# A change to a kernel

A Trainium2 kernel in raw Bass for eight cores. Each change is traced through the code before it is run; then its result is given, and at the end why.

## The inputs

From the reference program:

~~~python
D_MODEL = 1024
BATCH = 2
SEQ = 8192
DEPTH = 1
POOL_WIDTH = D_MODEL // 2
POOL_WINDOWS = (2, 4, 8, 16)
POOL_GROUPS = len(POOL_WINDOWS)
POOL_GROUP_WIDTH = POOL_WIDTH // POOL_GROUPS
HEAD_DIM = 64
N_Q_HEADS = (D_MODEL // 2) // HEAD_DIM
N_KV_HEADS = 2
GQA_GROUP = N_Q_HEADS // N_KV_HEADS
ATTN_WIDTH = N_Q_HEADS * HEAD_DIM
KV_WIDTH = N_KV_HEADS * HEAD_DIM
WINDOW = 128
BLOCK = 128
ROPE_THETA = 10000.0
N_BRANCHES = 2
RMS_EPS = 1e-5
IN_WIDTHS = (POOL_WIDTH, POOL_WIDTH, ATTN_WIDTH, KV_WIDTH, KV_WIDTH, ATTN_WIDTH, N_BRANCHES * D_MODEL)
IN_COLS = int(sum(IN_WIDTHS))
SPLIT_POINTS = [int(v) for v in np.cumsum(IN_WIDTHS)[:-1]]
def setup_inputs(seed: int = 0) -> dict:
    key = jax.random.key(seed)
    ks = jax.random.split(key, 11)
    f32 = jnp.float32
    x = jax.random.normal(ks[0], (BATCH, SEQ, D_MODEL), f32)
    norm_gain = 1.0 + 0.02 * jax.random.normal(ks[1], (DEPTH, D_MODEL), f32)
    w_in = jax.random.normal(ks[2], (DEPTH, D_MODEL, IN_COLS), f32) * D_MODEL ** -0.5
    pool_w = jax.random.normal(ks[3], (DEPTH, POOL_GROUPS, POOL_GROUP_WIDTH, POOL_GROUP_WIDTH), f32) * POOL_GROUP_WIDTH ** -0.5
    pool_scale = 1.0 + 0.1 * jax.random.normal(ks[4], (DEPTH, POOL_WIDTH), f32)
    attn_sinks = 0.5 * jax.random.normal(ks[5], (DEPTH, N_Q_HEADS), f32)
    w_branch_pool = jax.random.normal(ks[6], (DEPTH, POOL_WIDTH, D_MODEL), f32) * POOL_WIDTH ** -0.5
    w_branch_attn = jax.random.normal(ks[7], (DEPTH, ATTN_WIDTH, D_MODEL), f32) * ATTN_WIDTH ** -0.5
    w_out = jax.random.normal(ks[8], (DEPTH, D_MODEL, D_MODEL), f32) * D_MODEL ** -0.5
    final_gain = 1.0 + 0.02 * jax.random.normal(ks[9], (D_MODEL,), f32)
    return {"x": x, "norm_gain": norm_gain, "w_in": w_in, "pool_w": pool_w,
            "pool_scale": pool_scale, "attn_sinks": attn_sinks,
            "w_branch_pool": w_branch_pool, "w_branch_attn": w_branch_attn,
            "w_out": w_out, "final_gain": final_gain}
~~~

## The kernel

This version passes the check below. Parts that the changes do not touch are left out, as marked.

~~~python
import contextlib
import numpy as np
import concourse.bass as bass
import concourse.mybir as mybir
from concourse.bass_utils import run_bass_kernel_spmd
F32 = mybir.dt.float32
BF16 = mybir.dt.bfloat16
AF = mybir.ActivationFunctionType
ALU = mybir.AluOpType
NCORES = 8
D = 1024
SEQ = 8192
T = 2048
W = 512
NS = T // W
NT = 4
IN_COLS = 4352
RMS_EPS = 1e-5
# ... lines 19 to 24 stand in the diff
        self.nth = {}
        self.bank = {}
        self.held = {}
        self.count = {}
        self.free = list(range(8))
        self.holder = {}
    def add(self, *st):
        n = self.count.get(st[0], 0) + 1
        self.count[st[0]] = n
        self.nth[st] = n
        self.steps.append(st)
        return st
# ... lines 37 to 43 left out
        self.bank[st] = b
# ... lines 45 to 47 left out
    def two(self, *st):
        best = None
        for p in (0, 2, 4, 6):
            if p in self.free and p + 1 in self.free:
                age = max(self.free.index(p), self.free.index(p + 1)) + (100 if p >= 4 else 0)
                if best is None or age < best[0]:
                    best = (age, p)
        p = best[1]
        self.bank[st] = p
        self.held[st] = []
        for b in (p, p + 1):
            self.free.remove(b)
            if b in self.holder and self.holder[b] not in self.held[st]:
                self.held[st].append(self.holder[b])
            self.holder[b] = st
        return self.add(*st)
    def give(self, st):
        b = self.bank[st]
        self.free.append(b)
        if st[0] in ("S", "PV", "O"):
            self.free.append(b + 1)
def make_plan():
# ... lines 70 to 125 stand in the diff
        pl.add("PW", s, g)
    def b(s):
        pend = False
        pfin = None
        chunk("Z", s, 0)
        pz(s, 0)
        yield
        for t in range(NT):
            pl.give(pl.two("S", s, t, 0))
            if t > 0:
                chunk("Z", s, t)
            if pend:
                chunk("FT", s, t - 1)
            if pfin is not None:
                pl.add("PF", s, pfin)
                pfin = None
            yield
            pl.give(pl.two("S", s, t, 1))
            if t > 0:
                pz(s, t)
            yield ("qfree" if t == 3 else None)
            pv = pl.two("PV", s, t, 0)
            if t < 3:
                chunk("PU", s, t + 1)
                pfin = t + 1
            yield
            pl.add("PV1", s, t)
            pl.add("FD", s, t)
            pl.give(pv)
            pend = True
            yield
        yield
        chunk("FT", s, 3)
        yield
    def m(s):
        for oc in range(8):
# ... lines 162 to 167 left out
            bp = pl.one("BP", s, oc)
            ba = pl.one("BA", s, oc)
# ... lines 170 to 186 left out
    def chain(*gs):
        for g in gs:
            yield from g
    def drive(gens, ahead=None, on_qfree=None):
        gens = [g if isinstance(g, tuple) else (g, 1) for g in gens]
        while gens:
            for ent in list(gens):
                for _ in range(ent[1]):
                    try:
                        said = next(ent[0])
                    except StopIteration:
                        gens.remove(ent)
                        break
                    if said == "pf" and ahead is not None:
# ... lines 201 to 214 stand in the diff
            drive([b(s + 1), m(s)], ga)
            drive([chain(ga, a2(s + 2)), o(s)])
        else:
            drive([b(s + 1), (chain(m(s), o(s)), 2)])
    drive([m(NS - 1)])
    drive([o(NS - 1)])
    return pl
def build_program():
# ... lines 223 to 225 left out
    x_c = din("x_c", [T, D])
    x_h = din("x_h", [128, D])
    w_in_d = din("w_in_l", [128, 8, IN_COLS])
    puT_d = din("w_puT_l", [128, 4, D])
    w_bp_d = din("w_bp_l", [128, 4, D])
    w_ba_d = din("w_ba_l", [128, 4, D])
    w_out_d = din("w_out_l", [128, 8, D])
    pw_d = din("pool_w_l", [128, 4, 128])
    cst_d = din("cst", [128, NCST])
    fg_d = din("fg_b", [128, D])
    cos_d = din("cosT", [128, 128 + T])
    sin_d = din("sinT", [128, 128 + T])
    msk_d = din("masks", [128, 512])
    id_d = din("ident", [128, 128])
    out_c = nc.dram_tensor("out_c", [T, D], F32, kind="ExternalOutput").ap()
    pl = make_plan()
    nth, held, bankof = pl.nth, pl.held, pl.bank
    es = contextlib.ExitStack()
    def sb(name, shape, dt):
        return es.enter_context(nc.sbuf_tensor("sb_" + name, list(shape), dt))
    sems = {}
    def sem(name):
        if name not in sems:
            sems[name] = es.enter_context(nc.semaphore("s_" + name))
        return sems[name]
    with es:
        w_in = sb("w_in", [128, 8, IN_COLS], BF16)
        w_bp = sb("w_bp", [128, 4, D], BF16)
        w_ba = sb("w_ba", [128, 4, D], BF16)
        w_out = sb("w_out", [128, 8, D], BF16)
        puT = w_out[:, 0:4, :]
        pw = w_out[:, 4, 0:512].rearrange("p (g c) -> p g c", g=4)
        cst = sb("cst", [128, NCST], F32)
        fg = sb("fg", [128, D], F32)
        msk = sb("msk", [128, 512], BF16)
        idb = sb("idb", [128, 128], BF16)
        esink = sb("esink", [128, 8], F32)
        psc = sb("psc", [128, 4], F32)
        xa = [sb(f"xa{i}", [128, D], F32) for i in range(2)]
        xs = [sb(f"xs{i}", [128, D], BF16) for i in range(2)]
        hT = [sb(f"hT{i}", [128, 8, W], BF16) for i in range(2)]
        qf = sb("qkf", [128, W], F32)
        tf = sb("t2", [128, W], F32)
        cs = sb("cs", [128, W], F32)
        sn = sb("sn", [128, W], F32)
# ... lines 271 to 273 left out
        sz = sb("sz", [128, 512], F32)
        PT = [sb(f"PT{i}", [128, 2, 4, 128], BF16) for i in range(2)]
        go = [sb(f"go{i}", [128, 512], BF16) for i in range(2)]
        goT = [sb(f"goT{i}", [128, 4, W], BF16) for i in range(2)]
        pu = sb("pu", [128, 16 + W], F32)
        pA = sb("pA", [128, 16 + W], F32)
        pB = sb("pB", [128, 16 + W], F32)
        csh, snh = pA[:, 0:128], pB[:, 0:128]
        hist = sb("hist", [128, 4, 16], F32)
        pooled = sb("pooled", [128, W], F32)
        spz = sb("spz", [128, W], F32)
        gpT = [sb(f"gpT{i}", [128, 4, W], BF16) for i in range(2)]
        sg0 = sb("sg0", [128, W], F32)
# ... lines 287 to 299 stand in the diff
            return ps[:, i * 512:(i + 1) * 512].bitcast(BF16)
# ... lines 301 to 319 stand in the diff
                continue
            if st[0] == "LR":
                stores[i] += 1
                out_no[st] = stores[i]
# ... lines 324 to 329 stand in the diff
            return tile_no(s, t) % 9
        stat = {}
        for st in pl.steps:
            if st[0] in ("SQ", "O1"):
                stat[st] = len(stat)
        def fresh(seen, name, v):
            if seen.get(name, 0) >= v:
                return False
            seen[name] = v
            return True
# ... lines 340 to 369 stand in the diff
                    e.dma_start(out=dst, in_=src, max_dma_last_dim=4096).then_inc(sem("w_" + name), 16)
# ... lines 371 to 377 stand in the diff
                    e.wait_ge(sem("pool_ms"), j + 1)
                    e.tensor_tensor(out=st_rs[:, c:c + 1], in0=st_ms[:, c:c + 1],
# ... lines 380 to 405 stand in the diff
                        n = 16 + W
                        e.wait_ge(sem("act_pu"), nth[st])
                        if s == 0:
                            e.wait_ge(sem("dve_hist"), nth[("HP", HALO, g)])
# ... lines 410 to 412 left out
                        e.tensor_copy(out=hist[:, g, :], in_=pu[:, W:W + 16]).then_inc(sem("pool_hist"), 1)
                        if npu > 2:
                            e.wait_ge(sem("dve_pooled"), nth[("PF", s, g)] - 1)
                        else:
                            e.wait_ge(sem("dve_rope"), nth[("QK", HALO, 4)])
                        e.tensor_tensor(out=pA[:, 1:n], in0=pu[:, 1:n], in1=pu[:, 0:n - 1],
                                        op=ALU.add).then_inc(sem("pool_add"), 1)
# ... lines 420 to 437 left out
                    elif k == "OE":
                        i = xslot[("LR",) + st[1:]]
                        r0 = s * W + st[2] * 128
                        e.wait_ge(sem("dve_y"), nth[st])
                        e.dma_start(out=out_c[r0:r0 + 128, :], in_=xbuf[i][:, :]).then_inc(sem(f"out{i}"), 16)
# ... lines 443 to 445 left out
            def _(e):
                seen = {}
                def bank_free(st):
                    for h in held[st]:
                        if fresh(seen, FREES[h[0]], nth[h]):
                            e.wait_ge(sem(FREES[h[0]]), nth[h])
                def fm_chunk(st, c0, wname, n=W):
                    s = st[1]
                    last = 3 if s != HALO else 0
# ... lines 455 to 463 stand in the diff
                    for kc in range(8):
                        mm = e.matmul(bank(bankof[st], n), lhsT=w_in[:, kc, c0:c0 + 128], rhs=hT[s % 2][:, kc, 0:n],
                                      start=(kc == 0), stop=(kc == 7))
                    return mm
                def tm_chunk(st, c0, n, wname):
                    s, t = st[1], st[2]
                    if fresh(seen, "dve_hT", nth[("TR", s, t)]):
                        e.wait_ge(sem("dve_hT"), nth[("TR", s, t)])
                    if fresh(seen, "w_" + wname, 16):
                        e.wait_ge(sem("w_" + wname), 16)
                    bank_free(st)
                    for kc in range(8):
                        mm = e.matmul(bank(bankof[st], n), lhsT=hT[s % 2][:, kc, t * 128:(t + 1) * 128],
                                      rhs=w_in[:, kc, c0:c0 + n], start=(kc == 0), stop=(kc == 7))
                    return mm
                e.wait_ge(sem("dve_id"), 1)
# ... lines 480 to 487 stand in the diff
                            mm = e.transpose(out=tp[:, kc * 128:(kc + 1) * 128], in_=xs[i][:, kc * 128:(kc + 1) * 128],
                                             identity=idb[:, :])
                        mm.then_inc(sem("pe_hT"), 1)
                    elif k == "V":
                        tm_chunk(st, C_V, 128, "kv").then_inc(sem("pe_v"), 1)
                    elif k == "QK":
                        if st[2] == 4:
                            fm_chunk(st, C_K, "kv", 128 if s == HALO else W).then_inc(sem("pe_qk"), 1)
                        else:
                            fm_chunk(st, C_Q + st[2] * 128, "q").then_inc(sem("pe_qk"), 1)
                    elif k == "HP":
                        fm_chunk(st, C_PU + st[2] * 128, None, 128).then_inc(sem("pe_hp"), 1)
                    elif k == "PU":
# ... lines 501 to 507 stand in the diff
                                e.wait_ge(sem(name), 16)
                        bank_free(st)
# ... lines 510 to 516 stand in the diff
                        t, g = st[2], st[3]
                        if fresh(seen, "dve_rope", nth[("QK", s, 3)]):
                            e.wait_ge(sem("dve_rope"), nth[("QK", s, 3)])
                        bank_free(st)
                        rq = qT[:, :, t * 128:(t + 1) * 128]
                        for kb in range(2):
                            sl = (tile_no(s, t) - 1 + kb) % 9
                            mm = e.matmul(bank(bankof[st] + kb).rearrange("p (j q) -> p j q", j=4),
                                          lhsT=kZ[g][:, sl * 128:(sl + 1) * 128], rhs=rq,
                                          start=True, stop=True)
                        mm.then_inc(sem("pe_s"), 1)
                    elif k in ("PV", "PV1"):
# ... lines 529 to 531 left out
                        e.wait_ge(sem("dve_mask"), nth[("S", s, t, g)])
                        if fresh(seen, "act_v", nth[("V", s, t)]):
                            e.wait_ge(sem("act_v"), nth[("V", s, t)])
                        if k == "PV":
                            bank_free(st)
                        for j in range(4):
                            for kb in range(2):
                                sl = (tile_no(s, t) - 1 + kb) % 9
                                mm = e.matmul(ps[:, oa * 512 + j * 65:oa * 512 + j * 65 + 65], lhsT=PT[g][:, kb, j, :],
                                              rhs=vA[:, sl, g, :], start=(kb == 0), stop=(kb == 1))
                        mm.then_inc(sem("pe_pv"), 1)
                    elif k == "FT":
                        t = st[2]
                        e.wait_ge(sem("dve_go"), nth[("FD", s, t)])
                        bank_free(st)
                        tp = bank_bf(bankof[st])
                        for c in range(4):
                            mm = e.transpose(out=tp[:, c * 128:(c + 1) * 128], in_=go[t % 2][:, c * 128:(c + 1) * 128],
# ... lines 550 to 552 left out
                        fm_chunk(st, C_G0 + st[2] * 128, "g0").then_inc(sem("pe_g0"), 1)
                    elif k == "G1":
                        fm_chunk(st, C_G1 + st[2] * 128, "g1").then_inc(sem("pe_g1"), 1)
                    elif k == "BP":
# ... lines 557 to 560 left out
                            e.wait_ge(sem("w_bp"), 16)
                        bank_free(st)
                        for kc in range(4):
                            mm = e.matmul(bank(bankof[st]), lhsT=w_bp[:, kc, oc * 128:(oc + 1) * 128],
                                          rhs=gpT[s % 2][:, kc, :], start=(kc == 0), stop=(kc == 3))
                        mm.then_inc(sem("pe_bp"), 1)
                    elif k == "BA":
                        oc = st[2]
                        if fresh(seen, "act_goT", nth[("FT", s, 3)]):
                            e.wait_ge(sem("act_goT"), nth[("FT", s, 3)])
                        if fresh(seen, "w_ba", 16):
                            e.wait_ge(sem("w_ba"), 16)
                        bank_free(st)
                        for kc in range(4):
                            mm = e.matmul(bank(bankof[st]), lhsT=w_ba[:, kc, oc * 128:(oc + 1) * 128],
                                          rhs=goT[s % 2][:, kc, :], start=(kc == 0), stop=(kc == 3))
                        mm.then_inc(sem("pe_ba"), 1)
                    elif k in ("O0", "O1"):
# ... lines 579 to 587 left out
                        elif half == 0:
                            parts = [(h, kc) for h in range(2) for kc in range(7)]
                        else:
                            parts = [(h, 7) for h in range(2)]
                        for h, kc in parts:
                            if fresh(seen, "pool_m", nth[("BA", s, kc)]):
                                e.wait_ge(sem("pool_m"), nth[("BA", s, kc)])
                            mm = e.matmul(bank(y + h), lhsT=mT[:, kc, t * 128:(t + 1) * 128],
                                          rhs=w_out[:, kc, h * 512:(h + 1) * 512], start=(kc == 0), stop=(kc == 7))
                        if half == 1:
# ... lines 598 to 605 stand in the diff
                        x = ("LX",) + st[1:]
# ... lines 607 to 636 stand in the diff
                                     func=AF.Copy).then_inc(sem("act_v"), 1)
                    elif k == "FA":
                        e.wait_ge(sem("pe_fa"), nth[st])
                        e.activation(out=w_in[:, st[2], C_PU:C_PU + 512], in_=bank(bankof[st]),
                                     func=AF.Copy).then_inc(sem("act_fold"), 1)
                    elif k == "PU":
# ... lines 643 to 645 left out
                        e.activation(out=pu[:, 16:16 + W], in_=bank(bankof[st]), func=AF.Copy).then_inc(sem("act_pu"), 1)
                    elif k == "PZ":
                        e.wait_ge(sem("pe_pz"), nth[st])
                        if nth[st] > 1:
                            e.wait_ge(sem("dve_gp"), nth[st] - 1)
                        e.activation(out=spz[:, :], in_=bank(bankof[st]), func=AF.Tanh, scale=0.5).then_inc(sem("act_spz"), 1)
                    elif k == "Z":
# ... lines 653 to 658 stand in the diff
                        e.wait_ge(sem("pe_s"), nth[st])
                        e.activation(out=PT[g][:, :, :, :].rearrange("p a j q -> p (a j q)"), in_=pair(bankof[st]),
                                     func=AF.Exp, scale=0.125).then_inc(sem("act_exp"), 1)
                    elif k == "FT":
                        t = st[2]
                        e.wait_ge(sem("pe_goT"), nth[st])
                        e.activation(out=goT[s % 2][:, :, t * 128:(t + 1) * 128],
                                     in_=bank_bf(bankof[st])[:, 0:512].rearrange("p (c q) -> p c q", c=4),
                                     func=AF.Copy, scale=0.5).then_inc(sem("act_goT"), 1)
                    elif k == "G0":
# ... lines 669 to 671 left out
                        if s > 0 and st[2] == 0:
                            e.wait_ge(sem("act_so"), NT * s)
                        e.activation(out=sg0[:, :], in_=bank(bankof[st]), func=AF.Tanh, scale=0.5).then_inc(sem("act_g0"), 1)
                    elif k == "G1":
                        e.wait_ge(sem("pe_g1"), nth[st])
                        if nth[st] > 1:
                            e.wait_ge(sem("pool_m"), nth[st] - 1)
                        e.activation(out=sg1[:, :], in_=bank(bankof[st]), func=AF.Tanh, scale=0.5).then_inc(sem("act_g1"), 1)
                    elif k == "O1":
# ... lines 681 to 691 stand in the diff
                for g in range(2):
# ... lines 693 to 708 stand in the diff
                            e.wait_ge(sem("pe_g1"), nth[("G1", s - 2, 7)])
                        if s == 1 and t == 0:
                            e.wait_ge(sem("pe_hp"), 4)
                        e.tensor_tensor(out=hT[s % 2][:, :, t * 128:(t + 1) * 128],
                                        in0=bank_bf(bankof[st]).rearrange("p (k t) -> p k t", k=8), in1=gain_b,
                                        op=ALU.mult).then_inc(sem("dve_hT"), 1)
                    elif k == "QK":
                        n = 128 if s == HALO else W
                        c_, s_ = (csh, snh) if s == HALO else (cs, sn)
                        if s == HALO:
                            e.wait_ge(sem("csh"), 16)
                            e.wait_ge(sem("snh"), 16)
                        elif st[2] == 4:
                            e.wait_ge(sem("cs"), 16 * (s + 1))
                            e.wait_ge(sem("sn"), 16 * (s + 1))
                        e.wait_ge(sem("pe_qk"), nth[st])
# ... lines 725 to 731 stand in the diff
                                        op=ALU.mult).then_inc(sem("dve_sin"), 1)
                        e.tensor_tensor(out=tf[64:128, 0:n], in0=src[0:64, :], in1=s_[0:64, 0:n],
# ... lines 734 to 739 stand in the diff
                        e.wait_ge(sem("dve_cos"), nth[st])
                        if st[2] != 4:
                            e.tensor_tensor(out=qT[:, st[2], :], in0=qf[:, 0:n], in1=tf[:, 0:n],
                                            op=ALU.add).then_inc(sem("dve_rope"), 1)
                        else:
                            k0 = kslot(s, 0) * 128
                            for r in range(0, 128, 32):
                                if r == 96:
                                    e.wait_ge(sem("dve_kpart"), 3 * (s + 2))
# ... lines 749 to 758 stand in the diff
                                      in_=bank(bankof[st], 128)[:, 112:128]).then_inc(sem("dve_hist"), 1)
                    elif k == "PF":
                        g = st[2]
# ... lines 762 to 771 left out
                        else:
                            op.then_inc(sem("dve_edge"), 1)
                            ic = cst[:, CS_INVC + g * 16:CS_INVC + (g + 1) * 16]
                            e.tensor_tensor(out=oth[:, 0:16], in0=cur[:, 16:32], in1=ic,
                                            op=ALU.mult).then_inc(sem("dve_edge"), 1)
# ... lines 777 to 779 left out
                    elif k == "PZ":
                        e.wait_ge(sem("act_spz"), nth[st])
                        e.scalar_tensor_tensor(out=spz[:, :], in0=spz[:, :], scalar=1.0, in1=bank(bankof[st]),
                                               op0=ALU.add, op1=ALU.mult).then_inc(sem("dve_spz"), 1)
                    elif k == "PW":
                        g = st[2]
                        e.wait_ge(sem("dve_pooled"), nth[("PF", s, g)])
                        e.wait_ge(sem("dve_spz"), nth[st])
# ... lines 788 to 791 left out
                        e.scalar_tensor_tensor(out=gpT[s % 2][:, g, :], in0=pooled[:, :], scalar=psc[:, g:g + 1],
                                               in1=spz[:, :], op0=ALU.mult, op1=ALU.mult).then_inc(sem("dve_gp"), 1)
                    elif k == "Z":
                        e.wait_ge(sem("act_sz"), nth[st])
                        e.scalar_tensor_tensor(out=sz[:, :], in0=sz[:, :], scalar=1.0, in1=bank(bankof[st]),
                                               op0=ALU.add, op1=ALU.mult).then_inc(sem("dve_sz"), 1)
                    elif k == "S":
                        t, g = st[2], st[3]
                        m0 = 256 if (s == 0 and t == 0) else 0
# ... lines 801 to 810 stand in the diff
                        e.tensor_tensor(out=den[:, :].rearrange("p (g j) -> p g j", g=2), in0=O[:, :, :, 64],
                                        in1=esink[:, :].rearrange("p (g j) -> p g j", g=2),
                                        op=ALU.add).then_inc(sem("dve_den"), 1)
                        e.wait_ge(sem("dve_den"), nth[st])
                        e.reciprocal(out=rden[:, :], in_=den[:, :]).then_inc(sem("dve_rden"), 1)
                        e.wait_ge(sem("dve_rden"), nth[st])
                        e.wait_ge(sem("dve_sz"), nth[("Z", s, t)])
                        rb = rden[:, :].rearrange("p (g j) -> p g j", g=2).unsqueeze(3).to_broadcast([128, 2, 4, 64])
                        z4 = sz[:, :].rearrange("p (g j d) -> p g j d", g=2, j=4)
                        e.tensor_tensor(out=z4, in0=z4, in1=rb, op=ALU.mult).then_inc(sem("dve_szr"), 1)
# ... lines 821 to 823 left out
                        e.tensor_tensor(out=go[t % 2][:, :].rearrange("p (g j d) -> p g j d", g=2, j=4),
                                        in0=O[:, :, :, 0:64], in1=z4, op=ALU.mult).then_inc(sem("dve_go"), 1)
                    elif k == "BA":
# ... lines 827 to 829 left out
                        e.scalar_tensor_tensor(out=sg0[:, :], in0=sg0[:, :], scalar=1.0, in1=bank(bankof[("BP", s, oc)]),
                                               op0=ALU.add, op1=ALU.mult).then_inc(sem("dve_bp"), 1)
                        e.wait_ge(sem("pe_ba"), nth[st])
                        e.wait_ge(sem("act_g1"), nth[st])
                        e.scalar_tensor_tensor(out=sg1[:, :], in0=sg1[:, :], scalar=1.0, in1=bank(bankof[st]),
                                               op0=ALU.add, op1=ALU.mult).then_inc(sem("dve_ba"), 1)
                    elif k == "O1":
# ... lines 837 to 839 left out
                        e.wait_ge(sem(f"x{i}"), 16 * xload[x])
                        e.scalar_tensor_tensor(out=xbuf[i][:, :], in0=pair(bankof[("O",) + st[1:]]), scalar=0.5,
                                               in1=xbuf[i][:, :], op0=ALU.mult,
                                               op1=ALU.add).then_inc(sem("dve_res"), 1)
                    elif k == "OE":
                        i = xslot[("LR",) + st[1:]]
                        j = stat[("O1",) + st[1:]]
# ... lines 847 to 853 stand in the diff
    f32 = np.float32
    halves = lambda a, b: np.concatenate([h * 64 + d + np.arange(32) for d in (0, 32) for h in (a, b)])
    perm = np.concatenate([
# ... lines 857 to 859 left out
    kmaj = lambda w, kc: np.ascontiguousarray(w.reshape(kc, 128, w.shape[1]).transpose(1, 0, 2))
# ... lines 861 to 876 left out
    for c in range(NCORES):
# ... lines 878 to 888 left out
        cst = np.zeros((128, NCST), f32)
# ... lines 890 to 912 left out
~~~

## The check

Each version is built for the chip and then run in the instruction-level simulator with its race detector on. The run must end, and the outputs must be finite and agree with the reference within bounds. A version can fail by a data race, a semaphore race, a deadlock, NaN or inf, wrong values, a read of memory that it has not written, or a refusal by the build. The simulator fills memory that was never written with NaN and refuses most reads of bytes that still belong to an earlier tile.

## Change 1, to the kernel above

~~~diff
--- before.py
+++ after.py
@@ -19,6 +19,7 @@
 C_K, C_V, C_PU, C_Q, C_Z, C_PZ, C_G0, C_G1 = 0, 128, 256, 768, 1280, 1792, 2304, 3328
 CS_GAIN, CS_PSC, CS_SINK, CS_INVC, CS_NEGH, NCST = 0, 8, 12, 20, 84, 85
 HALO = -1
+NST = 8
 class Plan:
     def __init__(self):
         self.steps = []
@@ -70,56 +71,89 @@
     pl = Plan()
     def chunk(*st):
         pl.give(pl.one(*st))
-    def norm_tile(s, t):
-        chunk("TR", s, t)
     def a1(s):
-        head = s <= 1
         for t in range(2):
             pl.add("LX", s, t)
             pl.add("SQ", s, t)
-        if head:
-            for t in (2, 3):
-                pl.add("LX", s, t)
-                pl.add("SQ", s, t)
         pl.add("CP", s, 0)
         pl.add("CP", s, 1)
         yield
         pl.add("LT", s)
         for t in range(NT):
-            norm_tile(s, t)
-            if t + 2 < NT and not head:
+            chunk("TR", s, t)
+            if t + 2 < NT:
                 pl.add("LX", s, t + 2)
                 pl.add("SQ", s, t + 2)
-            if s > 0 and 0 < t < 3:
+            if 0 < t < 3:
                 chunk("V", s, t - 1)
             if t + 2 < NT:
                 pl.add("CP", s, t + 2)
             yield
-        if s == 0:
-            chunk("QK", HALO, 4)
-            chunk("V", HALO, 0)
-            for kc in range(8):
-                chunk("FA" if kc % 2 == 0 else "FB", 0, kc)
-            for g in range(4):
-                chunk("HP", HALO, g)
-            for t in range(NT):
-                chunk("V", 0, t)
-            yield
-        else:
-            chunk("V", s, 2)
-            yield
+        chunk("V", s, 2)
+        yield
         chunk("QK", s, 4)
-        if s > 0:
-            chunk("V", s, 3)
+        chunk("V", s, 3)
         yield
         yield
     def a2(s):
         for c in range(4):
             chunk("QK", s, c)
-            yield ("pf" if (s == 0 and c == 1) else None)
+            yield
         yield
         chunk("PU", s, 0)
         pl.add("PF", s, 0)
+        yield
+    def head():
+        for t in range(NT):
+            pl.add("SQ", 0, t)
+            pl.add("CPV", 0, t)
+            if t > 0:
+                chunk("TR", 0, t - 1)
+            if t > 1:
+                chunk("V", 0, t - 2)
+        pl.add("SQ", HALO, 0)
+        pl.add("CPV", HALO, 0)
+        chunk("TR", 0, 3)
+        chunk("V", 0, 2)
+        chunk("QK", 0, 4)
+        chunk("TR", HALO, 0)
+        chunk("V", 0, 3)
+        chunk("QK", HALO, 4)
+        chunk("V", HALO, 0)
+        for c in range(4):
+            chunk("QK", 0, c)
+        for kc in range(8):
+            chunk("FA", 0, kc)
+        for g in range(4):
+            chunk("HP", HALO, g)
+        chunk("PU", 0, 0)
+        pl.add("PF", 0, 0)
+    def b0():
+        for t in range(NT):
+            pl.give(pl.two("S", 0, t, 0))
+            chunk("Z", 0, t)
+            if t > 0:
+                chunk("FT", 0, t - 1)
+                if t > 1:
+                    pl.add("PF", 0, t - 1)
+            yield
+            pl.give(pl.two("S", 0, t, 1))
+            if t > 0:
+                pz(0, t - 1)
+                chunk("PU", 0, t)
+                if t == 1:
+                    pl.add("WOUT")
+            yield ("qfree" if t == 3 else None)
+            pv = pl.two("PV", 0, t, 0)
+            yield
+            pl.add("PV1", 0, t)
+            pl.add("FD", 0, t)
+            pl.give(pv)
+            yield
+        chunk("FT", 0, 3)
+        pl.add("PF", 0, 3)
+        yield
+        pz(0, 3)
         yield
     def pz(s, g):
         chunk("PZ", s, g)
@@ -201,14 +235,11 @@
                         next(ahead)
                     if said == "qfree" and on_qfree is not None:
                         gens.append((on_qfree, 1))
-    pl.add("SQ", HALO, 0)
-    pl.add("CP", HALO, 0)
-    norm_tile(HALO, 0)
-    pl.add("WMID")
-    g1 = a1(1)
-    drive([chain(a1(0), a2(0))], g1)
-    pl.add("WLATE")
-    drive([b(0), g1], on_qfree=a2(1))
+    head()
+    gb = b0()
+    for _ in range(4):
+        next(gb)
+    drive([gb, a1(1)], on_qfree=a2(1))
     for s in range(NS - 1):
         if s + 2 < NS:
             ga = a1(s + 2)
@@ -287,13 +318,14 @@
         sg1 = sb("sg1", [128, W], F32)
         mT = sb("mT", [128, 8, W], BF16)
         ro = [sb(f"ro{i}", [128, D], F32) for i in range(2)]
-        st_ss = sb("st_ss", [128, 4], F32)
-        st_ms = sb("st_ms", [128, 4], F32)
-        st_rs = sb("st_rs", [128, 4], F32)
+        st_ss = sb("st_ss", [128, NST], F32)
+        st_ms = sb("st_ms", [128, NST], F32)
+        st_rs = sb("st_rs", [128, NST], F32)
         den = sb("den", [128, 8], F32)
         rden = sb("rden", [128, 8], F32)
         ps = es.enter_context(nc.psum_tensor("ps", [128, 8 * 512], F32))
-        xbuf = [xa[0], xa[1], ro[0], ro[1]]
+        xhalo = mT[:, 0:4, :].rearrange("p k t -> p (k t)").bitcast(F32)
+        xbuf = [xa[0], xa[1], ro[0], ro[1], xhalo]
         def bank(i, n=512):
             return ps[:, i * 512:i * 512 + n]
         def bank_bf(i):
@@ -301,19 +333,18 @@
         def pair(i):
             return ps[:, i * 512:(i + 2) * 512]
         FREES = {"TR": "dve_hT", "V": "act_v", "QK": "dve_cos", "HP": "dve_hist", "PU": "act_pu",
-                 "PZ": "dve_spz", "FA": "act_fold", "FB": "dve_fold", "Z": "dve_sz", "S": "act_exp", "PV": "dve_go", "FT": "act_goT",
+                 "PZ": "dve_spz", "FA": "act_fold", "Z": "dve_sz", "S": "act_exp", "PV": "dve_go", "FT": "act_goT",
                  "G0": "act_g0", "G1": "act_g1", "BP": "dve_bp", "BA": "dve_ba", "O": "dve_res"}
-        xslot, xload, xprev = {("LX", HALO, 0): 0}, {("LX", HALO, 0): 1}, {}
-        loads, last = [1, 0, 0, 0], [("LX", HALO, 0), None, None, None]
+        xslot = {("LX", HALO, 0): 4, **{("LX", 0, t): t for t in range(NT)}}
+        xload = {st: 1 for st in xslot}
+        xprev = {}
+        loads, last = [1, 1, 1, 1], [("LX", 0, t) for t in range(NT)]
         stores, out_no = [0, 0, 0, 0], {}
-        na = 1
+        na = 0
         for st in pl.steps:
             if st[0] == "LX":
-                if st[1] <= 1:
-                    i = (1, 2, 3, 0)[st[2]]
-                else:
-                    i = na % 2
-                    na += 1
+                i = st[2] if st[1] == 1 else na % 2
+                na += st[1] > 1
             elif st[0] == "LR":
                 i = (2, 3, 0, 1)[st[2]] if st[1] >= 2 else 2 + st[2] % 2
             else:
@@ -324,6 +355,10 @@
             loads[i] += 1
             xslot[st], xload[st], xprev[st] = i, loads[i], last[i]
             last[i] = st
+        xs_no = {}
+        for st in pl.steps:
+            if st[0] == "TR":
+                xs_no[st[1:]] = len(xs_no)
         def tile_no(s, t):
             return 0 if s == HALO else 1 + NT * s + t
         def kslot(s, t):
@@ -340,30 +375,42 @@
         with nc.Block() as block:
             @block.sync
             def _(e):
-                e.dma_start(out=xa[0][:, :], in_=x_h[:, :]).then_inc(sem("x0"), 16)
+                def load_x(st):
+                    s, i = st[1], xslot[st]
+                    r0 = s * W + st[2] * 128
+                    src = x_h[:, :] if s == HALO else x_c[r0:r0 + 128, :]
+                    e.dma_start(out=xbuf[i][:, :], in_=src).then_inc(sem(f"x{i}"), 16)
+                def tables(s):
+                    c0 = 128 + s * W
+                    e.dma_start(out=cs[:, :], in_=cos_d[:, c0:c0 + W]).then_inc(sem("cs"), 16)
+                    e.dma_start(out=sn[:, :], in_=sin_d[:, c0:c0 + W]).then_inc(sem("sn"), 16)
+                load_x(("LX", 0, 0))
                 e.dma_start(out=cst[:, :], in_=cst_d[:, :]).then_inc(sem("cst"), 16)
                 e.dma_start(out=qf[:, 0:128], in_=id_d[:, :]).then_inc(sem("id"), 16)
-                e.dma_start(out=tf[:, 0:512], in_=msk_d[:, :]).then_inc(sem("msk"), 16)
+                for t in range(1, NT):
+                    load_x(("LX", 0, t))
+                tables(0)
+                load_x(("LX", HALO, 0))
                 e.dma_start(out=csh, in_=cos_d[:, 0:128]).then_inc(sem("csh"), 16)
                 e.dma_start(out=snh, in_=sin_d[:, 0:128]).then_inc(sem("snh"), 16)
+                e.dma_start(out=sz[:, :], in_=msk_d[:, :]).then_inc(sem("msk"), 16)
+                e.wait_ge(sem("w_z"), 16)
                 for st in pl.steps:
                     k, s = st[0], (st[1] if len(st) > 1 else None)
                     if k in ("LX", "LR"):
                         i, was = xslot[st], xprev[st]
-                        if was is not None and was[0] == "LX":
+                        if was[0] == "LX" and was[1] == 0:
+                            e.wait_ge(sem("dve_xs"), nth[("CPV",) + was[1:]])
+                        elif was[0] == "LX":
                             e.wait_ge(sem("act_xs"), nth[("CP",) + was[1:]])
-                        elif was is not None:
+                        else:
                             e.wait_ge(sem(f"out{i}"), 16 * out_no[was])
-                        r0 = s * W + st[2] * 128
-                        e.dma_start(out=xbuf[i][:, :], in_=x_c[r0:r0 + 128, :]).then_inc(sem(f"x{i}"), 16)
+                        load_x(st)
+                        if st == ("LX", 1, 3):
+                            e.dma_start(out=fg[:, :], in_=fg_d[:, :]).then_inc(sem("fg"), 16)
                     elif k == "LT":
-                        if s > 0:
-                            e.wait_ge(sem("dve_rope"), nth[("QK", s - 1, 3)])
-                        c0 = 128 + s * W
-                        e.dma_start(out=cs[:, :], in_=cos_d[:, c0:c0 + W]).then_inc(sem("cs"), 16)
-                        e.dma_start(out=sn[:, :], in_=sin_d[:, c0:c0 + W]).then_inc(sem("sn"), 16)
-                    elif k == "WLATE":
-                        e.dma_start(out=fg[:, :], in_=fg_d[:, :]).then_inc(sem("fg"), 16)
+                        e.wait_ge(sem("dve_rope"), nth[("QK", s - 1, 3)])
+                        tables(s)
             @block.gpsimd
             def _(e):
                 def wload(dst, src, name):
@@ -371,7 +418,7 @@
                 def wcols(c0, n, name):
                     wload(w_in[:, :, c0:c0 + n], w_in_d[:, :, c0:c0 + n], name)
                 def rstd(j, name, v):
-                    c = j % 4
+                    c = j % NST
                     e.wait_ge(sem(name), v)
                     e.tensor_scalar(out=st_ms[:, c:c + 1], in0=st_ss[:, c:c + 1], scalar1=1.0 / D, scalar2=RMS_EPS,
                                     op0=ALU.mult, op1=ALU.add).then_inc(sem("pool_ms"), 1)
@@ -380,26 +427,28 @@
                                     in1=cst[:, CS_NEGH:CS_NEGH + 1], op=ALU.pow).then_inc(sem("pool_rstd"), 1)
                 adds = 0
                 npu = 0
+                e.memset(den[:, :], 0.0).then_inc(sem("pool_zero"), 1)
                 e.memset(vA[:, :, :, :], 1.0).then_inc(sem("pool_ones"), 1)
-                wcols(C_K, 256, "kv")
-                wload(pw, pw_d[:, :, :], "pw")
-                wload(puT, puT_d[:, :, :], "puT")
-                wcols(C_Q, 512, "q")
-                wcols(C_Z, 512, "z")
                 e.wait_ge(sem("cst"), 16)
                 for st in pl.steps:
                     k, s = st[0], (st[1] if len(st) > 1 else None)
                     if k == "SQ":
                         rstd(stat[st], "act_ss", nth[st])
-                    elif k == "WMID":
-                        wcols(C_PZ, 512, "pz")
-                    elif k == "WLATE":
-                        wload(w_bp[:, :, :], w_bp_d[:, :, :], "bp")
-                        wload(w_ba[:, :, :], w_ba_d[:, :, :], "ba")
-                        wcols(C_G0, 1024, "g0")
-                        wcols(C_G1, 1024, "g1")
-                        e.wait_ge(sem("pe_fa"), 4)
-                        e.wait_ge(sem("pe_fb"), 4)
+                        if st == ("SQ", 0, 2):
+                            wcols(C_K, 256, "kv")
+                        elif st == ("SQ", 0, 3):
+                            wcols(C_Q, 512, "q")
+                        elif st == ("SQ", HALO, 0):
+                            wload(pw, pw_d[:, :, :], "pw")
+                            wload(puT, puT_d[:, :, :], "puT")
+                            wcols(C_Z, 512, "z")
+                            wcols(C_PZ, 512, "pz")
+                            wload(w_bp[:, :, :], w_bp_d[:, :, :], "bp")
+                            wload(w_ba[:, :, :], w_ba_d[:, :, :], "ba")
+                            wcols(C_G0, 1024, "g0")
+                            wcols(C_G1, 1024, "g1")
+                    elif k == "WOUT":
+                        e.wait_ge(sem("pe_fa"), 8)
                         wload(w_out[:, :, :], w_out_d[:, :, :], "out")
                     elif k == "PU":
                         g = st[2]
@@ -455,9 +504,8 @@
                     if fresh(seen, "dve_hT", nth[("TR", s, last)]):
                         e.wait_ge(sem("dve_hT"), nth[("TR", s, last)])
                     if wname is None:
-                        for name in ("act_fold", "dve_fold"):
-                            if fresh(seen, name, 4):
-                                e.wait_ge(sem(name), 4)
+                        if fresh(seen, "act_fold", 8):
+                            e.wait_ge(sem("act_fold"), 8)
                     elif fresh(seen, "w_" + wname, 16):
                         e.wait_ge(sem("w_" + wname), 16)
                     bank_free(st)
@@ -480,8 +528,11 @@
                 for st in pl.steps:
                     k, s = st[0], (st[1] if len(st) > 1 else None)
                     if k == "TR":
-                        i = tile_no(s, st[2]) % 2
-                        e.wait_ge(sem("act_xs"), nth[("CP",) + st[1:]])
+                        i = xs_no[st[1:]] % 2
+                        if s <= 0:
+                            e.wait_ge(sem("dve_xs"), nth[("CPV",) + st[1:]])
+                        else:
+                            e.wait_ge(sem("act_xs"), nth[("CP",) + st[1:]])
                         bank_free(st)
                         tp = bank_bf(bankof[st])
                         for kc in range(8):
@@ -501,7 +552,7 @@
                         fm_chunk(st, C_PU + st[2] * 128, None).then_inc(sem("pe_pu"), 1)
                     elif k == "PZ":
                         fm_chunk(st, C_PZ + st[2] * 128, "pz").then_inc(sem("pe_pz"), 1)
-                    elif k in ("FA", "FB"):
+                    elif k == "FA":
                         kc = st[2]
                         for name in ("w_pw", "w_puT"):
                             if fresh(seen, name, 16):
@@ -510,7 +561,7 @@
                         for g in range(4):
                             mm = e.matmul(bank(bankof[st])[:, g * 128:(g + 1) * 128], lhsT=puT[:, g, kc * 128:(kc + 1) * 128],
                                           rhs=pw[:, g, :], start=True, stop=True)
-                        mm.then_inc(sem("pe_fa" if k == "FA" else "pe_fb"), 1)
+                        mm.then_inc(sem("pe_fa"), 1)
                     elif k == "Z":
                         tm_chunk(st, C_Z, 512, "z").then_inc(sem("pe_z"), 1)
                     elif k == "S":
@@ -598,8 +649,8 @@
                             mm.then_inc(sem("pe_o"), 1)
             @block.scalar
             def _(e):
-                e.wait_ge(sem("cst"), 16)
-                e.activation(out=esink[:, :], in_=cst[:, CS_SINK:CS_SINK + 8], func=AF.Exp).then_inc(sem("act_esink"), 1)
+                e.wait_ge(sem("pool_zero"), 1)
+                e.activation(out=rden[:, :], in_=den[:, :], func=AF.Exp).then_inc(sem("act_warm"), 1)
                 for st in pl.steps:
                     k, s = st[0], (st[1] if len(st) > 1 else None)
                     if k == "SQ":
@@ -607,30 +658,33 @@
                         i = xslot[x]
                         j = stat[st]
                         e.wait_ge(sem(f"x{i}"), 16 * xload[x])
-                        if j >= 4:
-                            e.wait_ge(sem("pool_rstd"), j - 3)
-                        if s in (0, 1) and st[2] >= 2:
-                            e.activation(out=PT[st[2] - 2][:, :, :, :].rearrange("p a j q -> p (a j q)"),
-                                         in_=xbuf[i][:, :], func=AF.Square,
-                                         accum_out=st_ss[:, j % 4:j % 4 + 1]).then_inc(sem("act_ss"), 1)
+                        if j >= NST:
+                            e.wait_ge(sem("pool_rstd"), j + 1 - NST)
+                        if s <= 0:
+                            if j >= 2:
+                                e.wait_ge(sem("act_ss"), j - 1)
+                            junk = PT[j % 2][:, :, :, :].rearrange("p a j q -> p (a j q)")
                         else:
-                            n = tile_no(s, st[2])
-                            if n >= 2:
-                                e.wait_ge(sem("pe_hT"), n - 1)
-                            e.activation(out=xs[n % 2][:, :], in_=xbuf[i][:, :], func=AF.Square,
-                                         accum_out=st_ss[:, j % 4:j % 4 + 1]).then_inc(sem("act_ss"), 1)
+                            n = xs_no[st[1:]]
+                            e.wait_ge(sem("pe_hT"), n - 1)
+                            junk = xs[n % 2][:, :]
+                        e.activation(out=junk, in_=xbuf[i][:, :], func=AF.Square,
+                                     accum_out=st_ss[:, j % NST:j % NST + 1]).then_inc(sem("act_ss"), 1)
+                        if st == ("SQ", 0, 0):
+                            e.wait_ge(sem("cst"), 16)
+                            e.activation(out=esink[:, :], in_=cst[:, CS_SINK:CS_SINK + 8],
+                                         func=AF.Exp).then_inc(sem("act_esink"), 1)
                     elif k == "CP":
                         x = ("LX",) + st[1:]
-                        n = tile_no(s, st[2])
+                        n = xs_no[st[1:]]
                         j = stat[("SQ",) + st[1:]]
                         e.wait_ge(sem("pool_rstd"), j + 1)
-                        if n >= 2:
-                            e.wait_ge(sem("pe_hT"), n - 1)
+                        e.wait_ge(sem("pe_hT"), n - 1)
                         e.activation(out=xs[n % 2][:, :], in_=xbuf[xslot[x]][:, :], func=AF.Copy,
-                                     scale=st_rs[:, j % 4:j % 4 + 1]).then_inc(sem("act_xs"), 1)
+                                     scale=st_rs[:, j % NST:j % NST + 1]).then_inc(sem("act_xs"), 1)
                     elif k == "V":
                         e.wait_ge(sem("pe_v"), nth[st])
-                        if s == HALO:
+                        if nth[st] == 1:
                             e.wait_ge(sem("pool_ones"), 1)
                         e.activation(out=vA[:, kslot(s, st[2]), :, 0:64],
                                      in_=bank(bankof[st], 128).rearrange("p (g d) -> p g d", g=2),
@@ -653,6 +707,8 @@
                         e.wait_ge(sem("pe_z"), nth[st])
                         if nth[st] > 1:
                             e.wait_ge(sem("dve_go"), nth[st] - 1)
+                        else:
+                            e.wait_ge(sem("dve_msk"), 1)
                         e.activation(out=sz[:, :], in_=bank(bankof[st]), func=AF.Tanh, scale=0.5).then_inc(sem("act_sz"), 1)
                     elif k == "S":
                         g = st[3]
@@ -681,11 +737,12 @@
                         i = xslot[("LR",) + st[1:]]
                         j = stat[st]
                         e.wait_ge(sem("dve_res"), nth[st])
-                        e.wait_ge(sem("pool_rstd"), j - 3)
+                        if j >= NST:
+                            e.wait_ge(sem("pool_rstd"), j + 1 - NST)
                         if nth[st] > 1:
                             e.wait_ge(sem("act_so"), nth[st] - 1)
                         e.activation(out=sg0[:, :].bitcast(BF16), in_=xbuf[i][:, :], func=AF.Square,
-                                     accum_out=st_ss[:, j % 4:j % 4 + 1]).then_inc(sem("act_so"), 1)
+                                     accum_out=st_ss[:, j % NST:j % NST + 1]).then_inc(sem("act_so"), 1)
             @block.vector
             def _(e):
                 seen = {}
@@ -693,16 +750,22 @@
                     e.memset(kZ[g][:, :], 0.0).then_inc(sem("dve_zero"), 1)
                 e.wait_ge(sem("id"), 16)
                 e.tensor_copy(out=idb[:, :], in_=qf[:, 0:128]).then_inc(sem("dve_id"), 1)
-                e.wait_ge(sem("msk"), 16)
-                e.tensor_copy(out=msk[:, :], in_=tf[:, 0:512]).then_inc(sem("dve_id"), 1)
                 e.wait_ge(sem("cst"), 16)
                 e.tensor_scalar(out=psc[:, :], in0=cst[:, CS_PSC:CS_PSC + 4], scalar1=0.5, scalar2=None,
                                 op0=ALU.mult).then_inc(sem("dve_psc"), 1)
-                e.wait_ge(sem("act_esink"), 1)
                 gain_b = cst[:, CS_GAIN:CS_GAIN + 8].unsqueeze(2).to_broadcast([128, 8, 128])
                 for st in pl.steps:
                     k, s = st[0], (st[1] if len(st) > 1 else None)
-                    if k == "TR":
+                    if k == "CPV":
+                        x = ("LX",) + st[1:]
+                        n = xs_no[st[1:]]
+                        j = stat[("SQ",) + st[1:]]
+                        e.wait_ge(sem("pool_rstd"), j + 1)
+                        if n >= 2:
+                            e.wait_ge(sem("pe_hT"), n - 1)
+                        e.tensor_scalar(out=xs[n % 2][:, :], in0=xbuf[xslot[x]][:, :], scalar1=st_rs[:, j % NST:j % NST + 1],
+                                        scalar2=None, op0=ALU.mult).then_inc(sem("dve_xs"), 1)
+                    elif k == "TR":
                         t = st[2]
                         e.wait_ge(sem("pe_hT"), nth[st])
                         if s >= 2 and t == 0:
@@ -725,7 +788,7 @@
                         if nth[st] > 1:
                             e.wait_ge(sem("dve_rope"), nth[st] - 1)
                         else:
-                            e.wait_ge(sem("dve_id"), 2)
+                            e.wait_ge(sem("dve_id"), 1)
                             e.wait_ge(sem("dve_zero"), 2)
                         src = bank(bankof[st], n)
                         e.tensor_tensor(out=tf[0:64, 0:n], in0=src[64:128, :], in1=s_[64:128, 0:n],
@@ -734,6 +797,9 @@
                                         op=ALU.mult).then_inc(sem("dve_sin"), 1)
                         e.tensor_tensor(out=qf[:, 0:n], in0=src, in1=c_[:, 0:n],
                                         op=ALU.mult).then_inc(sem("dve_cos"), 1)
+                        if st == ("QK", 0, 0):
+                            e.wait_ge(sem("msk"), 16)
+                            e.tensor_copy(out=msk[:, :], in_=sz[:, :]).then_inc(sem("dve_msk"), 1)
                         if st[2] != 4 and s > 0:
                             e.wait_ge(sem("pe_s"), nth[("S", s - 1, 3, 1)])
                         e.wait_ge(sem("dve_sin"), 2 * nth[st])
@@ -749,10 +815,6 @@
                                 e.tensor_tensor(out=kZ[r // 32 % 2][r:r + 32, k0:k0 + n], in0=qf[r:r + 32, 0:n],
                                                 in1=tf[r:r + 32, 0:n], op=ALU.add
                                                 ).then_inc(sem("dve_kpart" if r < 96 else "dve_rope"), 1)
-                    elif k == "FB":
-                        e.wait_ge(sem("pe_fb"), nth[st])
-                        e.tensor_copy(out=w_in[:, st[2], C_PU:C_PU + 512],
-                                      in_=bank(bankof[st])).then_inc(sem("dve_fold"), 1)
                     elif k == "HP":
                         e.wait_ge(sem("pe_hp"), nth[st])
                         e.tensor_copy(out=hist[:, st[2], :],
@@ -801,10 +863,14 @@
                         mk = msk[:, m0:m0 + 256].rearrange("p (a q) -> p a q", a=2).unsqueeze(2) \
                             .to_broadcast([128, 2, 4, 128])
                         e.wait_ge(sem("act_exp"), nth[st])
+                        if nth[st] == 1:
+                            e.wait_ge(sem("dve_msk"), 1)
                         e.tensor_tensor(out=PT[g][:, :, :, :], in0=PT[g][:, :, :, :], in1=mk,
                                         op=ALU.mult).then_inc(sem("dve_mask"), 1)
                     elif k == "FD":
                         t = st[2]
+                        if nth[st] == 1:
+                            e.wait_ge(sem("act_esink"), 1)
                         oa = bankof[("PV", s, t, 0)]
                         O = pair(oa).rearrange("p (g c) -> p g c", g=2)[:, :, 0:260].rearrange("p g (j e) -> p g j e", e=65)
                         e.wait_ge(sem("pe_pv"), 2 * nth[st])
@@ -847,7 +913,7 @@
                         if fresh(seen, "fg", 16):
                             e.wait_ge(sem("fg"), 16)
                         e.wait_ge(sem("pool_rstd"), j + 1)
-                        e.scalar_tensor_tensor(out=xbuf[i][:, :], in0=xbuf[i][:, :], scalar=st_rs[:, j % 4:j % 4 + 1],
+                        e.scalar_tensor_tensor(out=xbuf[i][:, :], in0=xbuf[i][:, :], scalar=st_rs[:, j % NST:j % NST + 1],
                                                in1=fg[:, :], op0=ALU.mult, op1=ALU.mult).then_inc(sem("dve_y"), 1)
     return nc
 def _host_layout(x, norm_gain, w_in, pool_w, pool_scale, attn_sinks, w_branch_pool, w_branch_attn, w_out, final_gain):
~~~

### Trace

1. Hunks in order.
 - Plan: `NST = 8`. `a1`/`a2` lose their s = 0 branches. New `head()` and `b0()`; HALO goes after tile 3. `WMID`, `WLATE` and `FB` go; `CPV` and `WOUT` come.
 - Buffers: `st_ss/ms/rs` become 8 wide; `xhalo` aliases `mT[:, 0:4, :]`.
 - `xslot`, `xload`, `last` and `na` are re-seeded; `xs_no` numbers the TR steps.
 - Sync: first loads issued up front, mask staged in `sz`, `w_z` wait before the steps.
 - GpSimd: `den` memset, weight loads tied to SQ steps, `WOUT` after `pe_fa` 8.
 - PE: `act_fold` 8; TR indexed by `xs_no`, with `dve_xs` for s <= 0.
 - ScalarE: warm-up Exp into `rden`, junk in `PT`, moved `esink`, `dve_msk` wait.
 - VectorE: `CPV`, mask copy after `("QK", 0, 0)`, `dve_id` threshold 1, moved `dve_msk` and `act_esink` waits, `FB` branch removed.

2. `xhalo` shape: `mT` is [128, 8, 512] BF16, so four rows are 2048 bf16 elements, or 1024 fp32 after the bitcast. That equals D and matches `x_h` at [128, 1024]. The operand is legal, and its first writer is `load_x(("LX", HALO, 0))` on `x4`. `SQ(HALO)` waits `x4` for 16, since `xload` is 1.

3. Statistics slots: `stat` gives SQ(0,0..3) j = 0..3 and SQ(HALO) j = 4. No slot is shared in the head. The first reuse is SQ(1,3), j = 8, slot 0, and ScalarE waits `pool_rstd` for j+1-NST = 1. That covers GpSimd's read of `st_ss`. The reader of `st_rs` slot 0, CPV(0,0), feeds TR(0,0), and SQ(1,3) has n = 8 and waits `pe_hT` 7, so it follows that read.

4. `xs` slots: TR order is (0,0), (0,1), (0,2), (0,3), (HALO,0), (1,0), with numbers 0 to 5. CPV(0,2), n = 2, overwrites `xs[0]` after `pe_hT` 1, which is TR(0,0). CPV(HALO), n = 4, waits `pe_hT` 3, which is TR(0,2). In `head()` each of those TR steps comes earlier in the plan than the CPV that needs it. SQ(1,0) has n = 5 and waits 4, the TR(0,3) that read `xs[1]`. No ordering fault shows there.

5. Junk in `PT`: j = 0 and 1 write `PT[0]` and `PT[1]`; j = 2 waits `act_ss` 1, j = 3 waits 2, j = 4 waits 3. Each threshold is the increment of the SQ that last wrote the same buffer.

6. Can the `w_z` wait on sync stall the start? GpSimd issues `wcols(C_Z, 512, "z")` after the rstd of SQ(HALO). That rstd needs five x loads and `cst`, all issued by sync ahead of the wait. `w_kv` is issued after SQ(0,2). The wait is reachable.

7. Now VectorE's run through the head. Plan order is CPV(0,0), CPV(0,1), TR(0,0), CPV(0,2), TR(0,1), CPV(0,3), TR(0,2), CPV(HALO), TR(0,3), then QK(0,4), then TR(HALO,0), then QK(HALO,4). In the old plan `QK HALO` came inside `a1(0)` before `chunk("QK", s, 4)`. The new `head()` reverses those two: `chunk("QK", 0, 4)` stands before `chunk("TR", HALO, 0)` and `chunk("QK", HALO, 4)`.

8. Which thresholds in the QK branch depend on that order? `pe_qk`, `dve_rope`, `dve_sin` and `dve_cos` use `nth[st]`, which follows the plan: QK(0,4) is 1 and QK(HALO,4) is 2. The cs and sn waits are `16 * (s + 1)` = 16 for s = 0, met by `tables(0)`. `dve_id` 1 and `dve_zero` 2 are met by the preamble.

9. One threshold is tied to s instead: `e.wait_ge(sem("dve_kpart"), 3 * (s + 2))`, inside `if r == 96`. The increment is `.then_inc(sem("dve_kpart" if r < 96 else "dve_rope"), 1)`, so each k chunk adds three, at r = 0, 32 and 64. For HALO, s = -1, the target is 3; for s = 0 it is 6. Those numbers suit HALO first.

10. In the new order QK(0,4) is first. At r = 0, 32, 64 `dve_kpart` climbs to 1, 2, 3. At r = 96 VectorE waits for 6. The other three increments belong to QK(HALO,4), which lies later in the same VectorE instruction stream. No other printed line increments `dve_kpart`, and the PF, PW, FD, BA and O1 lines left out for VectorE also come later in that stream. VectorE cannot pass its own wait to reach them: the Trainium skill's overview gives each engine its own instruction stream and program counter, with semaphores as the only link between engines.

11. Is the line really still in force? The diff's last QK hunk begins at the `e.tensor_tensor(out=kZ[...` line just below the wait. The wait is neither removed nor rewritten, so `s + 2` stands.

12. What hangs behind it? VectorE never frees TR(HALO,0) (`dve_hT` 5) and never writes the r = 96 block of `kZ`. PE's QK(HALO,4) waits `dve_hT` for nth 5 and stops. ScalarE then stops at V(HALO). Sync stops at LX(1,0) or soon after, and no output tile is stored.

13. Does another failure come sooner? The warm-up Exp reads `den` after `pool_zero` 1, so those bytes are written. The QK(0,4) products write `tf` and `qf`; `qf` was read by the `idb` copy, and `dve_id` 1 closes that. The mask no longer occupies `tf`; it goes to `sz`, whose copy waits `msk` and lies beyond the stall. `tensor_scalar` in CPV has SBUF fp32 input, bf16 output and a [128, 1] scalar, a legal form. No race or refusal was found before the stall.

14. Weighing: the reordered head makes the first `dve_kpart` wait ask for 6 while only 3 increments can precede it on the same engine. This holds on every schedule. The riskiest new aliases, `xhalo` and the `PT` junk, traced clean. The forecast is a deadlock on VectorE at QK(0,4), r = 96.

Verdict before the run: it deadlocks (chance of passing: 3 in 100).

### Result

The version deadlocked.

~~~text
DeadlockException: Deadlock detected!
simulate(): machine quiescent with 5 timeline(s) still parked — deadlock:
  Core 0: DVE waits for an instruction of its own.
  Core 0: DVE is stuck at I-3973 (EventSemaphore, just before kernel.py:815): s_dve_kpart (Sem185) is 3 and must be >= 6. DVE I-3986 (TensorTensor, kernel.py:815) would add 1, but comes 13 instructions after this wait, on the same engine; 11 more instructions would add to it.
  Core 0: ACT is stuck at I-3314 (EventSemaphore, just before kernel.py:689): s_pe_v (Sem151) is 4 and must be >= 5. PE I-670 (Matmult, kernel.py:524) would add 1, but comes 18 instructions after I-652, where PE is stuck; 12 more instructions would add to it.
  Core 0: PL is stuck at I-160 (EventSemaphore, just before kernel.py:459): s_act_pu (Sem135) is 0 and must be >= 1. ACT I-3333 (Activation, kernel.py:700) would add 1, but comes 19 instructions after I-3314, where ACT is stuck; 15 more instructions would add to it.
  Core 0: SP is stuck at I-63 (EventSemaphore, just before kernel.py:385): s_dve_rope (Sem114) is 0 and must be >= 6. DVE I-3974 (TensorTensor, kernel.py:815) would add 1, but comes 1 instruction after I-3973, where DVE is stuck; 20 more instructions would add to it.
  Core 0: PE is stuck at I-652 (EventSemaphore, just before kernel.py:513): s_dve_hT (Sem150) is 4 and must be >= 5. DVE I-3976 (TensorTensor, kernel.py:775) would add 1, but comes 3 instructions after I-3973, where DVE is stuck; 12 more instructions would add to it.
~~~

## Trying a fix

Steps 9 and 10 found this fault: DVE's own wait on s_dve_kpart, 3 against 6, is QK(0,4)'s r == 96 wait. The threshold may ask for at most three times the k chunks reached in plan order, so the repair derives it from nth and leaves head() reordered.

~~~diff
--- before.py
+++ after.py
@@ -812,5 +812,6 @@
                             for r in range(0, 128, 32):
                                 if r == 96:
-                                    e.wait_ge(sem("dve_kpart"), 3 * (s + 2))
+                                    nk = sum(1 for q, v in nth.items() if q[0] == "QK" and q[2] == 4 and v <= nth[st])
+                                    e.wait_ge(sem("dve_kpart"), 3 * nk)
                                 e.tensor_tensor(out=kZ[r // 32 % 2][r:r + 32, k0:k0 + n], in0=qf[r:r + 32, 0:n],
                                                 in1=tf[r:r + 32, 0:n], op=ALU.add
~~~

The thresholds become 3 for QK(0,4), 6 for QK(HALO,4), then 9, 12 and 15, each reached by adds that stand before the wait on VectorE. The other printed thresholds of the new head follow nth or xs_no. The risk is a race that the stall hid: V(HALO) now has act_v 5, while PV(0,0) asks for 1, so slot 0 needs another cover, such as an earlier bank wait. That cover seems to hold, so a pass is likely. Chance of passing: 84 in 100.

The patched version passed the check.

The run confirms that the k chunks pass with thresholds taken from plan order; the patched version was not run on a chip. The patch cures the fault and gives up no overlap and no part of the change. The forecast's "follow nth or xs_no" is too wide: the `cs` and `sn` waits use `16 * (s + 1)`, and `act_fold` waits for a fixed 8. Its cover for slot 0 guessed at the left-out `one`.

## Why change 1 failed

The rule comes from the code: each k chunk in the QK branch adds three to `dve_kpart` before its own wait at `r == 96`, so that wait may ask for at most three times the k chunks reached in plan order, its own included. Before the change `a1(0)` placed the HALO chunk first, which made `s + 2` equal to that count.

A chip would hang too (not run), since VectorE's wait depends on instructions behind it in its own stream.

The trace in hindsight. Steps 9 and 10 decided it, and the message repeats their numbers. With the increment of I-3986 the message counts 12 still to come; HALO and s = 1, 2, 3 give 12 as well. That also settles step 10's reasoning past left-out VectorE lines.

Step 1 calls VectorE's `dve_msk` wait moved; the diff adds it new, and of the two only the `act_esink` wait is moved. The patched version passed, so the check found no second fault behind the stall.

To carry over. When a change reorders steps of a plan, search for wait targets computed from a step's index, such as `3 * (s + 2)`, rather than from its place in the plan, and recount them in the new order.
